# A change to a kernel

A Trainium2 kernel in raw Bass. Each change is traced through the code before it is run; then its result is given, and at the end why.

## The inputs

From the reference program:

~~~python
D_MODEL = 1024
BATCH = 1
SEQ = 512
DEPTH = 1
CHUNK = 64
D_MIX = D_MODEL
SSD_WIDTH = D_MIX // 2
ATTN_WIDTH = D_MIX - SSD_WIDTH
SSD_HEAD_DIM = 64
SSD_HEADS = SSD_WIDTH // SSD_HEAD_DIM
SSD_GROUPS = 2
SSD_HPG = SSD_HEADS // SSD_GROUPS
SSD_STATE = 128
SSD_CONV = 4
SSD_CHUNK = CHUNK
XBC_DIM = SSD_WIDTH + 2 * SSD_GROUPS * SSD_STATE
ATTN_HEAD_DIM = 64
ATTN_HEADS = ATTN_WIDTH // ATTN_HEAD_DIM
LEFT_CHUNKS = 8
BAND = (LEFT_CHUNKS + 1) * CHUNK
MAX_REL = 128
N_REL = 2 * MAX_REL + 1
FFN_DIM = 2816
FFN_CONV = 3
ADA_DIM = 6 * D_MODEL
IN_SIZES = (SSD_WIDTH, XBC_DIM, SSD_HEADS, ATTN_WIDTH, ATTN_WIDTH, ATTN_WIDTH)
IN_DIM = sum(IN_SIZES)
IN_SPLITS = [int(v) for v in np.cumsum(IN_SIZES)[:-1]]
EPS = 1e-6
N_HEADS_ATTN = 8
N_KV_HEADS = 2
HEAD_DIM_ATTN = 64
ATTN_GROUP = N_HEADS_ATTN // N_KV_HEADS
WINDOW = 128
ATTN_BLOCK = WINDOW
N_REL_BUCKETS = 32
REL_MAX_DISTANCE = 128
N_HEADS_MLSTM = 4
HEAD_DIM_MLSTM = 128
MLSTM_CHUNK = 64
CONV_WIDTH = 5
N_GROUPS = 4
def setup_inputs(seed=0):
    out = dict(first_inputs(seed))
    for name, value in second_inputs(seed + 1).items():
        if name != "x":
            out[name + "_2"] = value
    return out
def setup_inputs(seed=0):
    import zlib
    import numpy as np
    out = dict(_drawn_inputs(seed))
    spreads = {}
    factors = {'norm1_g_2': 2.852,
     'attn_q_gain_2': 8.0,
     'attn_k_gain_2': 8.0,
     'attn_sink_2': 8.0,
     'mlstm_conv_b_2': 62.773,
     'mlstm_out_gain_2': 24.881,
     'merge_b_2': 21.411,
     'b_router_expert_2': 15.778,
     'norm2_g_2': 8.0,
     'b_router_group_2': 6.636}
    for name, (base, spread) in spreads.items():
        noise = np.random.default_rng([zlib.crc32(name.encode()), seed]).standard_normal(out[name].shape)
        drawn = base * np.exp(spread * noise) if base else spread * noise
        out[name] = __import__('jax').numpy.asarray(drawn.astype(out[name].dtype))
    for name, factor in factors.items():
        out[name] = (out[name] * factor).astype(out[name].dtype)
    return out
~~~

## The kernel

This version passes the check below. Parts that the changes do not touch are left out, as marked.

~~~python
import math
from contextlib import ExitStack
import numpy as np
import concourse.bass as bass
from concourse import mybir
F32 = mybir.dt.float32
I32 = mybir.dt.int32
U32 = mybir.dt.uint32
ALU = mybir.AluOpType
ACT = mybir.ActivationFunctionType
AX = mybir.AxisListType.X
ds = bass.ds
P = 128
T = 512
NT = T // P
D = 1024
KD = D // P
# ... lines 18 to 27 left out
BUCKETS = 32
MH = 4
E = 32
EF = 512
CAP = 64
# ... lines 33 to 35 left out
COLS = {}
# ... lines 37 to 43 left out
ROWP = {}
# ... lines 45 to 50 left out
def bucket_runs():
    half, exact = BUCKETS // 2, BUCKETS // 4
# ... lines 53 to 57 left out
    runs, s = [], 0
# ... lines 59 to 63 left out
def two_blocks(nc, a, out, dbg=None, stop="end"):
    ctx = ExitStack()
    with ctx:
# ... lines 67 to 70 left out
        bank = [ctx.enter_context(nc.psum_tensor(f"bank{i}", [P, 512], F32)) for i in range(8)]
        SLOT = 4096
        ring = [sb(f"slot{i}", [P, SLOT]) for i in range(4)]
        upper = sb("upper", [P, 2 * SLOT])
        xT = sb("xT", [P, KD, T])
        hT = sb("hT", [P, KD, T])
        W = 16896
        arena = sb("arena", [P, W])
        cols = sb("cols", [P, NCOL])
        rows = sb("rows", [P, NROW])
        ident = sb("ident", [P, P])
        ones = sb("ones", [P, P])
        tri = sb("tri", [P, P])
        trib = sb("trib", [P, P])
        tris = sb("tris", [P, P])
        block1 = sb("block1", [P, P])
        fold = sb("fold", [P, 32])
        w_rt = sb("w_rt", [P, KD, 36])
# ... lines 89 to 96 left out
        def view(base, at, *shape):
            n = int(np.prod(shape))
            v = base[:, at:at + n]
            if len(shape) == 1:
                return v
            if len(shape) == 2:
                return v.rearrange("p (a b) -> p a b", b=shape[1])
            return v.rearrange("p (a b c) -> p a b c", b=shape[1], c=shape[2])
        sm_at = [0]
        def sm(*shape):
            at = sm_at[0]
# ... lines 108 to 110 left out
        def col(name, i=0, n=1):
            at, w = COLS[name]
            return cols[:, at + i:at + i + n]
        def row(name, i=0, n=None):
            at, w = ROWP[name]
# ... lines 116 to 163 left out
        sq2 = view(upper, 4096, 5, T)
        Wm2 = (view(arena, 0, NT, T), view(arena, 8240, NT, T))
        hm = view(upper, 6656, NT, P)
        rowv = view(arena, 3584, T)
# ... lines 168 to 174 stand in the diff
        pickb = view(arena, 8704, NT, P)
        wpick = view(arena, 9728, NT, P)
        pickO = (view(arena, 9728, NT, CAP), view(arena, 9984, NT, CAP))
        xsO = view(arena, 15936, KD, CAP)
# ... lines 179 to 181 left out
        sg = view(arena, 11264, EF)
        hE = view(arena, 11776, EF)
        ysb = view(arena, 12288, D)
        ws = [ring[0], ring[1], ring[2], ring[3], upper[:, 0:SLOT], upper[:, SLOT:2 * SLOT]]
        ws += [arena[:, SLOT:2 * SLOT], hT.rearrange("p k t -> p (k t)"), xT.rearrange("p k t -> p (k t)")]
        def slot(i, k, n):
            return ws[i][:, 0:k * n].rearrange("p (k n) -> p k n", n=n)
# ... lines 189 to 202 left out
        esk = sm(4)
        ssq = sm(4)
        rsq = sm(4)
# ... lines 206 to 214 left out
        one = sm(1)
# ... lines 216 to 223 left out
        names = """ld_cols ld_x ld_x2 sq_x ld_rows ld_small ld_tab e1_rdy bias1 bias2
        consts zeroed cact_rdy cwide_rdy ada_used ada_row ada_full mod_rdy h_part
        nsq nsum nvar nroot h_raw sq_part sq_sum
        dense_full act_free dve_free pads wide_full wide_row fold_full dt_raw
        s_full s_bias p_max p_exp p_norm pt_full pt_ev o_full o_ev
        conv_rdy conv_silu lx_rdy lx_exp alog_exp dta a_full a_rdy a_exp at_rdy e2_rdy row_var row_root
        xs_full xs_ev b_full b_ev cb_full cb_rdy r_full seg_rdy seg_exp mt_rdy xd_rdy y_full y_rdy y_sq y_nrm yt_full yt_ev h_upd
        up_full up_first up_g up_silu up_free up_seq up_sum up_s dn_full dn_free
# ... lines 232 to 240 stand in the diff
        gath = [sem(f"gathered{i}") for i in range(2)]
        owners, home = [], []
        def groups(n, who, banks=(0, 1, 2, 3)):
            first = len(owners)
            owners.extend(who[i % len(who)] for i in range(n))
            home.extend(banks[(first + i) % len(banks)] for i in range(n))
# ... lines 247 to 256 left out
        G_VA = groups(1, "V")
# ... lines 258 to 274 left out
        G_WO2 = groups(8, "V")
        def emptied(g):
            who = owners[g]
            return (S["act_free"] if who == "A" else S["dve_free"]), owners[:g + 1].count(who)
# ... lines 279 to 283 left out
        R = {}
# ... lines 285 to 297 left out
        slot_i = smi[:, 32:40]
# ... lines 299 to 302 left out
        mn = sb("mn", [P, 2 * P])
# ... lines 304 to 310 left out
        UPS = (0, 1, 5, 6, 3, 4, 2)
# ... lines 312 to 314 left out
        def up_quarter(u, p):
            at = UPS.index(p)
            return bank[4 * u + at // 2][:, (at % 2) * 256:(at % 2 + 1) * 256]
        XBANK = (0, 1, 2, 4)
        DIR = (slice(0, 4), slice(HD, HD + 4))
# ... lines 320 to 348 left out
        def _(sp):
            def load(tag, i, src, after=None):
                if after is not None:
                    sp.wait_ge(*after)
                sp.dma_start(ws[i][:, 0:src.shape[1]], src).then_inc(landed[i], 16)
                loads[i] += 1
                arrived[tag] = (landed[i], 16 * loads[i])
# ... lines 356 to 359 left out
            for n, name in enumerate(("ld_x", "ld_x2")):
                sp.dma_start(xT[:, 4 * n:4 * n + 4, :], x_in[:, 4 * n:4 * n + 4, :]).then_inc(S[name], 16)
# ... lines 362 to 386 left out
            if on("ffn"):
# ... lines 388 to 395 left out
                with sp.Fori(1, 5) as i:
                    for j in range(2):
                        sp.wait_ge(S["up_full"], i * 28 + (14 * j - 14))
                        sp.dma_start(ws[j][:, :], wu[ds(i * (2 * P) + j * P, P), :]).then_inc(landed[j], 16)
# ... lines 400 to 408 left out
            if on("ffn"):
                with sp.Fori(1, 4) as i:
                    for j in range(2):
                        sp.wait_ge(S["dn_full"], i * 2 + (j - 1))
                        sp.dma_start(ws[2 + j][:, 0:FFN], wd[ds(i * (2 * P) + j * P, P), :]).then_inc(landed[2 + j], 16)
# ... lines 414 to 420 left out
            if on("merge"):
# ... lines 422 to 427 left out
                load("wo2_0", 2, slab(a["w_out_2"], 0), dense(BA[7] + 1))
                load("wo2_1", 1, slab(a["w_out_2"], 1), dense(GM[3] + 1))
            if on("end"):
                wg, wu, wd = a["w_expert_gate_2"], a["w_expert_up_2"], a["w_expert_down_2"]
                def gate_of(e):
                    return wg[ds(e * P, P), :]
                def up_of(e):
# ... lines 435 to 453 stand in the diff
                        sp.dma_start(ws[7][:, :], up_of(e)).then_inc(S["ov_w"], 16)
                        sp.dma_start(ws[8][:, :], down_of(e)).then_inc(S["ov_w"], 16)
                        sp.wait_ge(S["ov_step"], i * OVS + 10)
# ... lines 457 to 466 stand in the diff
                    sp.wait_ge(S[used], i * 3 + (r // 6 + 1))
                    sp.dma_start(ws[at][:, :], of(i * 6 + (2 * ((r + 9) // 6) + (r + 9) % 2)))\
                      .then_inc(landed[at], 16)
                with sp.Fori(0, 4) as i:
# ... lines 471 to 474 left out
                for t in range(NT):
                    sp.wait_ge(S["comb"], LAST.index((t, 1)) + 1)
                    sp.dma_start(out[t * P:(t + 1) * P, :], xtok[:, t, :]).then_inc(S["out_st"], 16)
                sp.wait_ge(S["out_st"], 16 * NT)
            if dbg is not None:
                sp.wait_ge(S["vseq"], dbg["v"]) if dbg.get("v") else None
        @block.tensor
        def _(pe):
            def full_k(bk, lhs, rhs, n_k=KD, sl=None):
                dst = bank[bk][:, :] if sl is None else sl
# ... lines 485 to 489 left out
            def free(g):
                before = [i for i in range(g) if home[i] == home[g]]
                if before:
                    pe.wait_ge(*emptied(before[-1]))
            def feature(g, w, c0, src=None, parts=None):
                src = hT if src is None else src
# ... lines 496 to 500 left out
                ins.then_inc(S["dense_full"], 1)
            def token(g, w, t):
                free(g)
                full_k(home[g], lambda k: hT[:, k, t * P:(t + 1) * P], lambda k: w[:, k, :]).then_inc(S["dense_full"], 1)
# ... lines 505 to 538 left out
            def attention(items, first, q_of, k_of, v_of, nblk, pT, between, ready=None, room=None):
# ... lines 540 to 559 left out
                def values(j):
# ... lines 561 to 567 left out
                    dst = bank[2 + (x // 8) % 2]
# ... lines 569 to 632 left out
            if on("ssd"):
# ... lines 634 to 684 left out
                def cb(half):
# ... lines 686 to 690 left out
                    for c in range(2 * half, 2 * half + 2):
                        ch = slice(c * P, (c + 1) * P)
                        for g in range(2):
                            at = (c % 2) * 256 + g * P
# ... lines 695 to 697 left out
                def decays(c):
# ... lines 699 to 703 left out
                    for e in range(4):
                        for b, r in enumerate(ROWS8):
                            at = r.start + 4 * b + e
# ... lines 707 to 802 left out
            if on("ffn"):
# ... lines 804 to 807 left out
                def product(j, u, p):
                    w, sums = slot(j, KD, 512), Sw[j]
                    a_, g_ = slice(u * P, u * P + P), slice(256 + u * P, 256 + u * P + P)
                    lhs, rhs = ((w[:, 0:4, a_], h_quarter(0, 0)), (w[:, 4:8, a_], h_quarter(1, 0)),
# ... lines 812 to 866 left out
            if on("proj2"):
# ... lines 868 to 874 left out
                for t in range(NT):
                    ins = full_k(0, lambda k: hT[:, k, t * P:(t + 1) * P], lambda k: wkv[:, k, P:2 * P],
                                 sl=bank[home[G_VA]][:, t * P:(t + 1) * P])
# ... lines 878 to 901 left out
            if on("att2"):
# ... lines 903 to 940 left out
                def k2(h, k0, n):
                    po, kv = HD * (h % 2), h // 4
                    src = qaT[:, 4, :] if kv == h % 2 else kaS
# ... lines 944 to 962 left out
            if on("mlstm"):
# ... lines 964 to 997 left out
                pe.wait_ge(*emptied(G_OM + 2))
                pe.wait_ge(*emptied(G_OM + 3))
                pe.wait_ge(*emptied(G_MK))
                def spread(h):
                    if h:
                        pe.wait_ge(S["w_exp"], 8 * h)
                    for d in range(2):
                        at = DIR[d].start + h
# ... lines 1006 to 1014 left out
                def sums_of(x):
# ... lines 1016 to 1019 left out
                    for t in range(NT):
                        js = list(range(t + 1)) if d == 0 else list(range(t, NT))
                        dst = bank[2 + t // 2][:, (t % 2) * (P + 1):(t % 2 + 1) * (P + 1)]
# ... lines 1023 to 1026 left out
                def turn_head(h):
                    pe.wait_ge(S["hm_fin"], h + 1)
                    for half in range(2):
                        if h or half:
                            pe.wait_ge(S["hmt_ev"], 2 * h + half)
# ... lines 1032 to 1056 left out
            if on("merge"):
# ... lines 1058 to 1067 left out
                pe.wait_ge(S["hmt_ev"], 2 * MH)
                pe.wait_ge(S["w_rdy"], 32)
                come("wm")
                for m in range(KD):
                    for _ in branch(BM[m], slot(0, 4, D), m, ymT):
# ... lines 1073 to 1112 stand in the diff
                    for f in range(4):
                        k = 4 * (x % 2) + f
                        ins = pe.transpose(bank[XBANK[x % 4]][:, f * P:(f + 1) * P], xT[:, k, (x // 2) * P:(x // 2 + 1) * P],
                                           ident[:, :])
                    ins.then_inc(S["xk_full"], 1)
# ... lines 1118 to 1132 stand in the diff
                    return ins
                def pick_rows(x, n):
                    for f in range(4):
                        c = slice((4 * x + f) * P, (4 * x + f + 1) * P)
                        for t in range(NT):
                            ins = pe.matmul(bank[x][:, f * P:f * P + n], xtok[:, t, c], pick[:, t, 0:n],
                                            start=(t == 0), stop=(t == NT - 1))
                    ins.then_inc(S["xt_full"], 1)
                def turn_inner():
                    for f in range(4):
# ... lines 1143 to 1154 stand in the diff
                    else:
                        pe.wait_ge(S["pick_rdy"], E // 2 + 1)
                        for t in range(NT):
                            ins = pe.transpose(bank[5][:, t * P:(t + 1) * P], wpick[:, t, :], ident[:, :])
# ... lines 1159 to 1163 left out
                    for b in range(2):
                        pe.wait_ge(landed[at[4 + b][0]], at[4 + b][1])
                    pe.wait_ge(S["ht_ev"], p + 1)
# ... lines 1167 to 1172 left out
                pe.wait_ge(S["xk_ev"], 2 * NT)
                pe.wait_ge(S["ov_step"], 1)
                n_more = pe.value_load(smi[0:1, 40:41], min_val=0, max_val=OVB)
                def block_of(i):
                    with pe.If(n_more > i):
                        pe.wait_ge(S["ov_step"], i * OVS + 2)
# ... lines 1179 to 1182 left out
                        ins.then_inc(S["ov_step"], 1)
                        pe.wait_ge(S["ov_w"], i * 48 + 48)
                        pe.wait_ge(S["ov_step"], i * OVS + 4)
# ... lines 1186 to 1188 left out
                        ins.then_inc(S["ov_step"], 1)
                        pe.wait_ge(S["ov_step"], i * OVS + 7)
                        for f in range(4):
                            ins = pe.transpose(bank[4][:, f * P:(f + 1) * P], hE[:, f * P:(f + 1) * P], ident[:, :])
                        ins.then_inc(S["ov_step"], 1)
                        pe.wait_ge(S["ov_step"], i * OVS + 9)
                        w = slot(8, 4, D)
                        for half in range(2):
                            ins = full_k(0, lambda k: hET[:, k, 0:CAP], lambda k: w[:, k, half * 512:(half + 1) * 512], n_k=4,
                                         sl=bank[6 + half][0:CAP, :])
# ... lines 1199 to 1204 stand in the diff
                pick_rows(1, P)
                pair(0, [placed(0, c) for c in range(6)], first=True)
                with pe.Fori(0, 4) as i:
                    for q in range(1, 4):
# ... lines 1209 to 1211 left out
                pe.wait_ge(S["xt_ev"], E + 1)
                for n, (t, half) in enumerate(LAST):
                    pe.wait_ge(S["yy_ev"], E // 2 + half)
                    pe.matmul(bank[n][:, :], wpT[:, t, :], ysb[:, half * 512:(half + 1) * 512], start=True, stop=True)\
                      .then_inc(S["add_full"], 1)
        def bmid(v, n):
            return v.unsqueeze(1).to_broadcast([v.shape[0], n, v.shape[1]])
        def blast(v, n):
            return v.unsqueeze(len(v.shape)).to_broadcast(list(v.shape) + [n])
        @block.vector
        def _(ve):
            done = {n: 0 for n in S}
            def tell(ins, name):
                ins.then_inc(S[name], 1)
                done[name] += 1
                return done[name]
            def own(name):
                ve.wait_ge(S[name], done[name])
            def seq(ins):
                tell(ins, "vseq")
                own("vseq")
            def empty(g):
                dst, f = dest[g]
                ve.wait_ge(S["dense_full"], g + 1)
# ... lines 1236 to 1247 left out
            def squares_added(sq, m, part, last):
                ve.wait_ge(S["sq_part"], part)
                ins = ve.tensor_tensor(sq[:, 0, :], sq[:, 0, :], sq[:, m, :], ALU.add)
                if last:
                    tell(ins, "sq_sum")
                else:
                    seq(ins)
# ... lines 1255 to 1497 left out
            if on("ffn"):
# ... lines 1499 to 1513 left out
                t2, t3, t4 = Tq[:, 0:4, :], Tq[:, 4:8, :], Tq[:, 8:12, :]
# ... lines 1515 to 1517 left out
                def slab(n, j, after, nth):
                    sums = after is not None
                    for u in range(2):
                        at = n * 14 + ((8 if sums else 6) if u else 0)
                        q = [up_quarter(u, p) for p in range(7)]
                        def full(*ps):
# ... lines 1524 to 1562 left out
                        dst = actT[:, n * 2 + u, :] if isinstance(n, int) else actT.rearrange("p f t -> p (f t)")[:, ds(at_, T)]
# ... lines 1564 to 1676 left out
            if on("mlstm"):
# ... lines 1678 to 1686 left out
                def gated(m):
                    ve.wait_ge(*emptied(GA[m]))
                    ve.wait_ge(S["dense_full"], BA[m] + 1)
                    tell(ve.tensor_tensor(mgA[:, m, :], mgA[:, m, :], bank[home[BA[m]]][:, :], ALU.mult), "dve_free")
                ve.wait_ge(S["dense_full"], G_MK + 1)
# ... lines 1692 to 1699 left out
                for x in range(2 * MH):
# ... lines 1701 to 1731 left out
                    if d == 1:
# ... lines 1733 to 1735 left out
                        seq(ve.reciprocal(rsq, rsq))
                        for t in range(NT):
                            ins = ve.scalar_tensor_tensor(hm[:, t, :], hm[:, t, :], rsq[:, t:t + 1],
                                                          row("out_gain", h * P, P), ALU.mult, ALU.mult)
                        seq(ins)
                        ve.wait_ge(S["z_sig"], 1)
                        tell(ve.tensor_tensor(hm, hm, omtok[:, :, h * P:(h + 1) * P], ALU.mult), "hm_fin")
# ... lines 1743 to 1748 stand in the diff
                    ve.wait_ge(S["dense_full"], BM[m] + 1)
                    tell(ve.tensor_tensor(mg, mg, bank[home[BM[m]]][:, :], ALU.mult), "dve_free")
                    own("dve_free")
                    tell(ve.tensor_tensor(uT[:, m, :], mgA[:, m, :], mg, ALU.add), "u_rdy")
                for m in range(KD):
                    ve.wait_ge(S["dense_full"], G_WO2 + m + 1)
                    tell(ve.tensor_tensor(xT[:, m, :], bank[home[G_WO2 + m]][:, :], xT[:, m, :], ALU.add), "dve_free")
# ... lines 1756 to 1762 stand in the diff
                seq(ve.tensor_copy(R["io"], io_i))
                seq(ve.tensor_scalar(R["r4"], R["io"][:, 0:4], -1.0, 4.0, ALU.mult, ALU.add))
                seq(ve.tensor_scalar(R["g7"], R["io"][:, 0:7], float(CAP), float(CAP), ALU.mult, ALU.add))
                seq(ve.tensor_scalar(R["bs"], R["io"], -float(CAP), float(CAP * (E - 1)), ALU.mult, ALU.add))
                seq(ve.tensor_scalar(R["t1"], R["io"], float(CAP), None, ALU.mult))
# ... lines 1768 to 1787 stand in the diff
                own("lg_rdy")
                seq(ve.tensor_scalar(R["g1"], R["gs"], 0.0, None, ALU.is_equal))
                seq(ve.tensor_tensor(R["g1"], R["g1"], bmid(R["r4"], NT), ALU.mult))
                seq(ve.tensor_reduce(R["gx"], R["g1"], AX, ALU.max))
                seq(ve.tensor_tensor(R["g1"], R["g1"], blast(R["gx"], 4), ALU.is_equal))
# ... lines 1793 to 1802 left out
                tell(ve.tensor_tensor(R["d"], R["top"][:, :, 1], R["top"][:, :, 0], ALU.subtract), "top_rdy")
                io4 = bmid(R["io"], NT)
                seq(ve.tensor_tensor(R["oh1"], io4, R["ix"][:, :, 0:1].to_broadcast([P, NT, E]), ALU.is_equal))
# ... lines 1806 to 1832 stand in the diff
                            ins = ve.tensor_scalar(dst_[:, t, :], R["row"], R["sl"][:, b, t:t + 1], rsq[:, t:t + 1],
                                                   ALU.is_equal, ALU.mult)
                    ins.then_inc(S["pick_part"], 1)
                    ve.wait_ge(S["pick_part"], i * 2 + 1)
                    ve.tensor_tensor(pick, pick, pickb, ALU.add).then_inc(S["pick_rdy"], 1)
                    if weighted:
                        ve.wait_ge(S["pick_rdy"], i + 1)
                        for t in range(NT):
                            for b, dst_ in enumerate((wpick, pickb)):
                                ins = ve.tensor_scalar(dst_[:, t, :], R["row"], R["sl"][:, b, t:t + 1], wt[:, b, t:t + 1],
                                                       ALU.is_equal, ALU.mult)
                        ins.then_inc(S["pick_part"], 1)
# ... lines 1845 to 1850 stand in the diff
                picks(0)
                ve.memset(hE, 0.0)
                seq(ve.tensor_scalar(R["slo"], R["sl"], float(P - E * CAP), None, ALU.add))
            if on("end"):
                n2 = col("norm2", 0, 8)
                def rows_turned(p):
                    for x in range(2):
                        ve.wait_ge(S["xt_full"], p * 2 + (x + 1))
                        ve.tensor_tensor(xsT[:, 4 * x:4 * x + 4, :], bank[x][:, :].rearrange("p (f t) -> p f t", t=P),
                                         blast(n2[:, 4 * x:4 * x + 4], P), ALU.mult).then_inc(S["xt_ev"], 1)
                def pair(p, first, last):
                    ve.wait_ge(S["sil_rdy"], p + 1)
                    ve.wait_ge(S["uu_full"], p + 1)
                    if not first:
                        ve.wait_ge(S["ht_full"], p)
# ... lines 1866 to 1869 left out
                def block_of(i):
                    with ve.If(n_more > i):
                        ve.wait_ge(S["ov_step"], i * OVS + 1)
                        ve.tensor_scalar(R["be"][0:1, 1, :], R["cin"][0:1, :], 0.0, None, ALU.is_le).then_inc(S["ov_own"], 1)
                        ve.wait_ge(S["ov_own"], i * 5 + 1)
                        ve.tensor_reduce(R["bx"][0:1, 0:1], R["be"][0:1, 1, :], AX, ALU.add).then_inc(S["ov_own"], 1)
                        ve.wait_ge(S["ov_own"], i * 5 + 2)
                        ve.tensor_scalar(R["bx"][0:1, 0:1], R["bx"][0:1, 0:1], float(E - 1), None, ALU.min)\
                          .then_inc(S["ov_own"], 1)
                        ve.wait_ge(S["ov_own"], i * 5 + 3)
# ... lines 1880 to 1883 left out
                                ins = ve.tensor_scalar(pickO[b][:, t, :], R["row"][:, 0:CAP], R["slo"][:, b, t:t + 1],
                                                       rsq[:, t:t + 1], ALU.is_equal, ALU.mult)
                        ins.then_inc(S["ov_own"], 1)
                        ve.wait_ge(S["ov_own"], i * 5 + 4)
                        ve.tensor_scalar(R["slo"], R["slo"], float(-CAP), None, ALU.add).then_inc(S["ov_own"], 1)
                        ve.wait_ge(S["ov_own"], i * 5 + 5)
                        ve.tensor_tensor(pickO[0], pickO[0], pickO[1], ALU.add).then_inc(S["ov_step"], 1)
                        ve.wait_ge(S["ov_step"], i * OVS + 3)
# ... lines 1892 to 1895 left out
                        ins.then_inc(S["ov_step"], 1)
                        ve.wait_ge(S["ov_step"], i * OVS + 6)
                        ve.tensor_tensor(hE[0:CAP, :], sg[0:CAP, :], bank[3][0:CAP, :], ALU.mult).then_inc(S["ov_step"], 1)
# ... lines 1899 to 1902 left out
                ve.wait_ge(S["lg_exp"], 2)
# ... lines 1904 to 1924 left out
                for n, (t, half) in enumerate(LAST):
                    ve.wait_ge(S["add_full"], n + 1)
                    c = slice(half * 512, (half + 1) * 512)
                    tell(ve.tensor_tensor(xtok[:, t, c], xtok[:, t, c], bank[n][:, :], ALU.add), "comb")
        @block.scalar
        def _(ac):
            done = {n: 0 for n in S}
            def act(dst, src, f, name=None, **kw):
                ins = nc.scalar.activation(dst, src, f, **kw)
                if name:
                    ins.then_inc(S[name], 1)
                    done[name] += 1
            def own(name):
                ac.wait_ge(S[name], done[name])
            def empty(g, f=ACT.Copy):
                dst, fac = dest[g]
# ... lines 1941 to 2138 left out
            if on("att2"):
# ... lines 2140 to 2147 left out
                ac.wait_ge(S["zeroed"], 16 * (ROWS - (E - 2) * CAP) // P)
                attention(ATT2, NI, pr2, pr2T, True, between=taken)
                taken(NI)
            if on("mlstm"):
                def sigmoid(g, dst, b):
                    ac.wait_ge(S["dense_full"], g + 1)
# ... lines 2154 to 2167 left out
                def turned(h):
                    for half in range(2):
                        ac.wait_ge(S["hmt_full"], 2 * h + half + 1)
# ... lines 2171 to 2208 left out
                gate_m(5)
                turned(MH - 1)
                gate_m(6)
                gate_m(7)
# ... lines 2213 to 2226 stand in the diff
                    t, half = x // 2, slice((x % 2) * 512, (x % 2 + 1) * 512)
                    ac.wait_ge(S["xk_full"], x + 1)
                    if x == 4:
                        ac.wait_ge(S["lg_rdy"], 1)
                        act(R["ge"], R["gs"], ACT.Exp, "lg_exp")
                    act(xtok[:, t, half], bank[XBANK[x % 4]][:, :], ACT.Copy, "xk_ev")
                ac.wait_ge(S["top_rdy"], 1)
                act(R["ed"], R["d"], ACT.Exp, "lg_exp")
            if on("end"):
                def pair(p, first, last):
# ... lines 2237 to 2240 left out
                    if last:
                        ac.wait_ge(S["xt_full"], E + 1)
                        nc.scalar.activation(wpT.rearrange("p t s -> p (t s)"), bank[5][:, :], ACT.Copy).then_inc(S["xt_ev"], 1)
                    ac.wait_ge(S["ht_full"], p + 1)
                    nc.scalar.activation(hET.rearrange("p k r -> p (k r)"), bank[4][:, :], ACT.Copy).then_inc(S["ht_ev"], 1)
# ... lines 2246 to 2251 left out
                    nc.scalar.activation(ysb[:, 512:D], bank[7][:, :], ACT.Copy).then_inc(S["yy_ev"], 1)
# ... lines 2253 to 2255 left out
                ac.wait_ge(S["ov_step"], 1)
                n_more = ac.value_load(smi[0:1, 40:41], min_val=0, max_val=OVB)
                def block_of(i):
                    with ac.If(n_more > i):
                        ac.wait_ge(S["ov_step"], i * OVS + 5)
                        nc.scalar.activation(sg[0:CAP, :], bank[2][0:CAP, :], ACT.Silu).then_inc(S["ov_step"], 1)
                        ac.wait_ge(S["ov_step"], i * OVS + 8)
                        nc.scalar.activation(hET[:, :, 0:CAP], bank[4][:, :].rearrange("p (k r) -> p k r", r=P)[:, :, 0:CAP], ACT.Copy)\
                            .then_inc(S["ov_step"], 1)
                        ac.wait_ge(S["ov_step"], i * OVS + 10)
                        nc.scalar.activation(ysb[0:CAP, 0:512], bank[6][0:CAP, :], ACT.Copy)
                        nc.scalar.activation(ysb[0:CAP, 512:D], bank[7][0:CAP, :], ACT.Copy).then_inc(S["ov_step"], 1)
                        ac.wait_ge(S["ov_step"], i * OVS + 11)
                        ac.dma_start(ys_d[ds(i * CAP + E * CAP, CAP), :], ysb[0:CAP, :]).then_inc(S["ov_st"], 16)
                        ac.wait_ge(S["ov_st"], i * 16 + 16)
# ... lines 2271 to 2279 left out
        def _(po):
# ... lines 2281 to 2339 left out
def kernel(**inp):
# ... lines 2341 to 2343 left out
    one = {k: (v[0] if k not in ("x", "c", "final_norm_w", "rel_bias_table_2") else v) for k, v in x.items()}
    cvals = {
# ... lines 2346 to 2349 left out
        "norm2": one["norm2_g_2"], "q_gain": np.tile(one["attn_q_gain_2"], 2), "k_gain": np.tile(one["attn_k_gain_2"], 2),
# ... lines 2351 to 2387 left out
~~~

## The check

Each version is built for the chip and then run in the instruction-level simulator with its race detector on. The run must end, and the outputs must be finite and agree with the reference within bounds. A version can fail by a data race, a semaphore race, a deadlock, NaN or inf, wrong values, a read of memory that it has not written, or a refusal by the build. The simulator fills memory that was never written with NaN and refuses most reads of bytes that still belong to an earlier tile.

## Change 1, to the kernel above

~~~diff
--- before.py
+++ after.py
@@ -168,7 +168,7 @@
         uT = view(upper, 0, KD, T)
         mgA = view(arena, 10288, KD, T)
         mgM2 = (view(arena, 14384, 4, T), view(arena, 8240, 4, T))
-        sqr = view(arena, 4096, KD, T)
+        sqr = view(arena, 8704, KD, T)
         lgw = view(arena, 8192, T)
         xtok = view(arena, 0, NT, D)
         pick = view(arena, 8192, NT, P)
@@ -232,9 +232,9 @@
         gt_rdy vt_rdy scan_rdy m_rdy m_exp
         qsq qsum qvar qroot qn_rdy swapped ms_full u_full wd_rdy w_exp w_rdy n_full hm_rdy hm_sq hm_fin hmt_full hmt_ev
         u_rdy z_sig
-        xk_full xk_ev ss_full xg_rdy lw_ev lg_full lg_rdy lg_exp top_rdy oh_rdy rank_full
+        xk_full xk_ev ss_full wr_rdy lw_ev lg_full lg_rdy lg_exp top_rdy oh_rdy rank_full
         pick_part pick_rdy xt_full xt_ev g_full uu_full sil_rdy he_rdy yy_full yy_ev y_st
-        ht_full ht_ev ov_w ov_st ov_step ov_own ov_sp add_full comb out_st
+        ht_full ht_ev ov_w ov_back ov_st ov_step ov_own ov_sp add_full comb out_st
         vseq pseq""".split()
         S = {n: sem(n) for n in names}
         landed = [sem(f"landed{i}") for i in range(9)]
@@ -435,19 +435,22 @@
                     return wu[ds(e * P, P), :]
                 def down_of(e):
                     return wd[ds(e * P, P), :]
+                load("ring6", 6, gate_of(2), (S["hm_fin"], MH))
                 load(("eg", 1), 3, gate_of(1), dense(GM[7] + 1))
+                load("ring7", 7, gate_of(3))
                 load(("eg", 0), 0, gate_of(0), dense(BM[7] + 1))
                 load(("ed", 1), 5, down_of(1))
                 load(("ed", 0), 2, down_of(0), dense(G_WO2 + 4))
                 load(("eu", 0), 1, up_of(0), dense(G_WO2 + 8))
                 load(("eu", 1), 4, up_of(1))
-                sp.wait_ge(S["ss_full"], 1)
-                sp.wait_ge(S["lg_full"], 4)
-                sp.wait_ge(S["xk_full"], 2 * NT)
+                load("ring8", 8, up_of(2), (S["xk_full"], 2 * NT))
                 sp.wait_ge(S["ov_step"], 1)
                 n_more = sp.value_load(smi[0:1, 40:41], min_val=0, max_val=OVB)
                 def block_of(i):
                     with sp.If(n_more > i):
+                        if i == 0:
+                            for r in (6, 7, 8):
+                                sp.wait_ge(landed[r], 16)
                         sp.wait_ge(S["ov_step"], i * OVS + 2)
                         e = sp.value_load(smi[0:1, 41:42], min_val=0, max_val=E - 1)
                         sp.dma_start(ws[6][:, :], gate_of(e)).then_inc(S["ov_w"], 16)
@@ -457,10 +460,10 @@
                         sp.sem_inc(S["ov_sp"], 1)
                         if i + 1 < OVB:
                             block_of(i + 1)
+                        if i == 0:
+                            for r, src in ((6, gate_of(2)), (7, gate_of(3)), (8, up_of(2))):
+                                sp.dma_start(ws[r][:, :], src).then_inc(S["ov_back"], 16)
                 block_of(0)
-                load("ring6", 6, gate_of(2))
-                load("ring7", 7, gate_of(3))
-                load("ring8", 8, up_of(2))
                 def next_slab(i, r):
                     used, of = ("g_full", "uu_full", "yy_full")[r % 6 // 2], (gate_of, up_of, down_of)[(r + 9) % 6 // 2]
                     at = turn9[r % 9]
@@ -1073,40 +1076,54 @@
                         pass
                 pe.wait_ge(S["u_rdy"], KD)
                 def logits(k):
-                    pe.wait_ge(S["xg_rdy"], k + 2)
+                    if k == 0:
+                        pe.wait_ge(S["wr_rdy"], 1)
+                    pe.wait_ge(*emptied(G_WO2 + k + 1))
                     for b in range(2):
-                        ins = pe.matmul(bank[4][64 * b:64 * b + 36, :], w_rt[:, k + b, :], hT[:, k + b, :],
+                        ins = pe.matmul(bank[4][64 * b:64 * b + 36, :], w_rt[:, k + b, :], xT[:, k + b, :],
                                         start=(k == 0), stop=(k == 4))
                     if k == 4:
                         ins.then_inc(S["lg_full"], 1)
-                def logits_of(k, at):
-                    pe.wait_ge(S["xg_rdy"], k + 1)
+                def logits_of(k):
+                    pe.wait_ge(*emptied(G_WO2 + k))
                     for t in range(NT):
-                        ins = pe.matmul(bank[5][:, at + t * 36:at + (t + 1) * 36], hT[:, k, t * P:(t + 1) * P], w_rt[:, k, :],
-                                        start=True, stop=True)
-                    ins.then_inc(S["lg_full"], 1)
-                for m in range(KD):
+                        ins = pe.matmul(bank[6][:, t * 36:(t + 1) * 36], xT[:, k, t * P:(t + 1) * P], w_rt[:, k, :],
+                                        start=False, stop=(k == KD - 1))
+                    return ins
+                def squares_of(m):
+                    for t in range(NT):
+                        ins = pe.matmul(bank[7][:, 256 + t:257 + t], sqr[:, m, t * P:(t + 1) * P], ones[:, 0:1],
+                                        start=(m == 0), stop=(m == KD - 1))
+                    return ins
+                def gathered():
+                    pe.wait_ge(S["lw_ev"], 2)
+                    for t in range(NT):
+                        for b in range(2):
+                            r = slice(64 * b, 64 * b + 36)
+                            pe.matmul(bank[6][:, t * 36:(t + 1) * 36], lgw[r, t * P:(t + 1) * P], ident[r, r],
+                                      start=(b == 0), stop=False)
+                    logits_of(6)
+                    pe.wait_ge(S["sq_sum"], 4)
+                    squares_of(0)
+                for m in range(KD - 1):
                     i, c = m // 4, m % 4
                     if c == 0:
                         come(f"wo2_{i}")
                     feature(G_WO2 + m, slot((2, 1)[i], KD, 512), c * P, uT)
                     if m in (2, 4, 6):
                         logits(m - 2)
-                pe.wait_ge(S["lw_ev"], 2)
-                for t in range(NT):
-                    for b in range(2):
-                        r = slice(64 * b, 64 * b + 36)
-                        ins = pe.matmul(bank[6 + b][:, t * 36:(t + 1) * 36], lgw[r, t * P:(t + 1) * P], ident[r, r],
-                                        start=True, stop=True)
-                ins.then_inc(S["lg_full"], 1)
-                logits_of(6, 0)
+                g = G_WO2 + KD - 1
+                free(g)
+                for k in range(KD):
+                    if k == 6:
+                        gathered()
+                    ins = pe.matmul(bank[home[g]][:, :], slot(1, KD, 512)[:, k, 3 * P:4 * P], uT[:, k, :], start=(k == 0),
+                                    stop=(k == KD - 1))
+                ins.then_inc(S["dense_full"], 1)
             if on("route"):
-                pe.wait_ge(S["sq_sum"], 4)
-                for t in range(NT):
-                    ins = pe.matmul(bank[7][:, 256 + t:257 + t], sqr[:, 0, t * P:(t + 1) * P], ones[:, 0:1], start=True, stop=True)
-                ins.then_inc(S["ss_full"], 1)
-                logits_of(7, 144)
-                pe.wait_ge(*emptied(G_WO2 + 7))
+                logits_of(KD - 1).then_inc(S["lg_full"], 1)
+                pe.wait_ge(S["sq_part"], 4 * KD)
+                squares_of(KD - 1).then_inc(S["ss_full"], 1)
                 for x in range(2 * NT):
                     if x >= 4:
                         pe.wait_ge(S["xk_ev"], x - 3)
@@ -1118,15 +1135,23 @@
                 pe.wait_ge(S["oh_rdy"], 1)
                 oh = R["ohs"].rearrange("p t e -> p (t e)")
                 pe.matmul(bank[3][:, 0:NT * E], tris[:, :], oh, start=True, stop=True)
-                pe.matmul(bank[3][:, NT * E:2 * NT * E], ones[:, :], oh, start=True, stop=True).then_inc(S["rank_full"], 1)
+                for t in range(NT):
+                    pe.matmul(bank[3][:, NT * E:(NT + 1) * E], ones[:, :], oh[:, t * E:(t + 1) * E], start=(t == 0), stop=(t == NT - 1))
+                for t in range(1, NT):
+                    ins = pe.matmul(bank[3][:, t * E:NT * E], ones[:, :], oh[:, 0:(NT - t) * E], start=False, stop=True)
+                ins.then_inc(S["rank_full"], 1)
+                for _ in range(16):
+                    pe.matmul(bank[7][:, 0:P], ones[:, :], ident[:, :], start=True, stop=True)
             if on("end"):
                 base = [arrived[(n, b)][1] for b in range(2) for n in ("eg", "eu", "ed")]
                 base += [16] * 3
                 def placed(i, c):
                     at = turn9[c % 9]
                     return at, i * 32 + (base[at] + 16 * (c // 9))
-                def both_k(n_k, lhs, rhs, dst):
+                def both_k(n_k, lhs, rhs, dst, later=None):
                     for k in range(n_k):
+                        if later is not None and k == 4:
+                            pe.wait_ge(*later)
                         for b in range(2):
                             ins = pe.matmul(dst[b * CAP:(b + 1) * CAP, :], lhs(b, k), rhs(b, k), start=(k == 0),
                                             stop=(k == n_k - 1))
@@ -1143,12 +1168,13 @@
                         ins = pe.transpose(bank[4][:, f * P:(f + 1) * P], hE[:, f * P:(f + 1) * P], ident[:, :])
                     ins.then_inc(S["ht_full"], 1)
                 def pair(p, at, first=False, last=False):
-                    pe.wait_ge(S["xt_ev"], p * 2 + 2)
+                    pe.wait_ge(S["xt_ev"], p * 2 + 1)
                     for half, full in enumerate(("g_full", "uu_full")):
                         for b in range(2):
                             pe.wait_ge(landed[at[2 * half + b][0]], at[2 * half + b][1])
                         both_k(KD, lambda b, k: xsT[:, k, b * CAP:(b + 1) * CAP],
-                               lambda b, k: slot(at[2 * half + b][0], KD, EF)[:, k, :], bank[2 + half]).then_inc(S[full], 1)
+                               lambda b, k: slot(at[2 * half + b][0], KD, EF)[:, k, :], bank[2 + half],
+                               (S["xt_ev"], p * 2 + 2) if half == 0 else None).then_inc(S[full], 1)
                     if not last:
                         pe.wait_ge(S["pick_rdy"], p + 2)
                         pick_rows(0, P)
@@ -1199,6 +1225,8 @@
                         ins.then_inc(S["ov_step"], 1)
                         if i + 1 < OVB:
                             block_of(i + 1)
+                        if i == 0:
+                            pe.wait_ge(S["ov_back"], 48)
                 block_of(0)
                 pe.wait_ge(S["pick_rdy"], 1)
                 pick_rows(0, P)
@@ -1743,6 +1771,8 @@
                     for m in {2: (3,), 4: (4,)}.get(x, ()):
                         gated(m)
             if on("merge"):
+                ve.wait_ge(S["ld_small"], 32)
+                tell(ve.tensor_tensor(w_rt[:, :, :], w_rt[:, :, :], blast(col("norm2", 0, 8), 36), ALU.mult), "wr_rdy")
                 for m in range(KD):
                     mg = mgM2[m // 4][:, m % 4, :]
                     ve.wait_ge(*emptied(GM[m]))
@@ -1756,7 +1786,7 @@
                     if 2 <= m < KD - 1:
                         squares_added(sqr, m - 1, 3 * KD + m, False)
                     if m == KD - 2:
-                        squares_added(sqr, m, 3 * KD + m + 1, False)
+                        squares_added(sqr, m, 3 * KD + m + 1, True)
                         ve.wait_ge(S["lg_full"], 1)
                         tell(ve.tensor_copy(lgw[64:100, :], bank[4][64:100, :]), "lw_ev")
             if on("route"):
@@ -1768,20 +1798,13 @@
                 for b in range(P // E):
                     ins = ve.tensor_scalar(R["row"][:, b * E:(b + 1) * E], R["io"], float(b * E), None, ALU.add)
                 seq(ins)
-                ve.memset(R["fs"][:, 0, :], 0.0)
-                ve.wait_ge(S["lg_full"], 2)
-                seq(ve.tensor_copy(R["la"], bank[6][:, 0:NT * 36].rearrange("p (t e) -> p t e", e=36)))
-                seq(ve.tensor_tensor(R["la"], R["la"], bank[7][:, 0:NT * 36].rearrange("p (t e) -> p t e", e=36), ALU.add))
-                ve.wait_ge(S["lg_full"], 3)
-                seq(ve.tensor_tensor(R["la"], R["la"], bank[5][:, 0:NT * 36].rearrange("p (t e) -> p t e", e=36), ALU.add))
-                squares_added(sqr, KD - 1, 4 * KD, True)
+                seq(ve.memset(R["be"][:, 0, :], 0.0))
                 ve.wait_ge(S["ss_full"], 1)
                 tell(ve.tensor_scalar(rsq, bank[7][:, 256:256 + NT], 1.0 / D, EPS, ALU.mult, ALU.add), "row_var")
                 ve.wait_ge(S["row_root"], NT + MH + 1)
                 seq(ve.reciprocal(rsq, rsq))
-                ve.wait_ge(S["lg_full"], 4)
-                seq(ve.tensor_tensor(R["lg"], R["la"], bank[5][:, NT * 36:2 * NT * 36].rearrange("p (t e) -> p t e", e=36), ALU.add))
-                seq(ve.tensor_tensor(R["lg"], R["lg"], blast(rsq, 36), ALU.mult))
+                ve.wait_ge(S["lg_full"], 2)
+                seq(ve.tensor_tensor(R["lg"], bank[6][:, 0:NT * 36].rearrange("p (t e) -> p t e", e=36), blast(rsq, 36), ALU.mult))
                 seq(ve.tensor_tensor(R["lg"], R["lg"], bmid(row("b_router"), NT), ALU.add))
                 seq(ve.tensor_reduce(R["gm"], R["lg"][:, :, 0:4], AX, ALU.max))
                 tell(ve.tensor_tensor(R["gs"], R["lg"][:, :, 0:4], blast(R["gm"], 4), ALU.subtract), "lg_rdy")
@@ -1806,27 +1829,20 @@
                 seq(ve.tensor_tensor(R["oh2"], io4, R["ix"][:, :, 1:2].to_broadcast([P, NT, E]), ALU.is_equal))
                 tell(ve.tensor_tensor(R["ohs"], R["oh1"], R["oh2"], ALU.add), "oh_rdy")
                 ve.wait_ge(S["rank_full"], 1)
-                tot_ = bank[3][:, NT * E:2 * NT * E].rearrange("p (t e) -> p t e", e=E)
+                ranks = bank[3][:, 0:NT * E].rearrange("p (t e) -> p t e", e=E)
                 fs = R["fs"]
-                seq(ve.tensor_copy(fs[:, 1, :], tot_[:, 0, :]))
-                for t in (1, 2):
-                    seq(ve.tensor_tensor(fs[:, t + 1, :], fs[:, t, :], tot_[:, t, :], ALU.add))
-                seq(ve.tensor_tensor(R["ct"], fs[:, 3, :], tot_[:, 3, :], ALU.add))
-                seq(ve.tensor_tensor(R["cm"], blast(R["ct"], 7), bmid(R["g7"], E), ALU.is_gt))
+                seq(ve.tensor_tensor(R["cm"], blast(bank[3][:, NT * E:(NT + 1) * E], 7), bmid(R["g7"], E), ALU.is_gt))
                 seq(ve.tensor_reduce(R["nb"], R["cm"], AX, ALU.add))
-                seq(ve.tensor_scalar(R["be"][:, 0, :], R["nb"], 0.0, None, ALU.mult))
                 seq(ve.tensor_tensor_scan(R["cin"], R["nb"], R["be"][:, 0, :], 0.0, ALU.add, ALU.add))
                 tell(ve.tensor_copy(smi[0:1, 40:41], R["cin"][0:1, E - 1:E]), "ov_step")
-                seq(ve.tensor_tensor(R["rk"], fs, bank[3][:, 0:NT * E].rearrange("p (t e) -> p t e", e=E), ALU.add))
                 seq(ve.tensor_tensor(R["adj"], R["cin"], R["nb"], ALU.subtract))
                 seq(ve.scalar_tensor_tensor(R["adj"], R["adj"], float(CAP), R["bs"], ALU.mult, ALU.add))
-                seq(ve.scalar_tensor_tensor(R["t2"], R["rk"], float(CAP), bmid(R["adj"], NT), ALU.is_ge, ALU.mult))
-                seq(ve.tensor_tensor(R["rk"], R["rk"], bmid(R["t1"], NT), ALU.add))
+                ve.scalar_tensor_tensor(R["t2"], ranks, float(CAP), bmid(R["adj"], NT), ALU.is_ge, ALU.mult)
+                seq(ve.tensor_tensor(R["rk"], ranks, bmid(R["t1"], NT), ALU.add))
                 seq(ve.tensor_tensor(fs, R["rk"], R["t2"], ALU.add))
                 for b, oh in enumerate(("oh1", "oh2")):
                     seq(ve.tensor_tensor(R["t2"], R[oh], R["fs"], ALU.mult))
                     seq(ve.tensor_reduce(R["sl"][:, b, :], R["t2"], AX, ALU.add))
-                seq(ve.tensor_copy(slot_i, R["sl"].rearrange("p b t -> p (b t)")))
                 def picks(i, weighted=False):
                     for t in range(NT):
                         for b, dst_ in enumerate((pick, pickb)):
@@ -1845,6 +1861,8 @@
                         ve.wait_ge(S["pick_part"], i * 2 + 2)
                         ve.tensor_tensor(wpick, wpick, pickb, ALU.add).then_inc(S["pick_rdy"], 1)
                         return
+                    if isinstance(i, int) and i == 0:
+                        ve.tensor_copy(slot_i, R["sl"].rearrange("p b t -> p (b t)"))
                     ve.tensor_scalar(R["sl"], R["sl"], float(-P), None, ALU.add).then_inc(S["pick_part"], 1)
                     ve.wait_ge(S["pick_part"], i * 2 + 2)
                     ve.wait_ge(S["pick_rdy"], i + 1)
@@ -2213,14 +2231,11 @@
             if on("route"):
                 for m in range(KD):
                     ac.wait_ge(*emptied(G_WO2 + m))
-                    if m < KD - 1:
-                        act(hT[:, m, :], xT[:, m, :], ACT.Copy, "xg_rdy", scale=col("norm2", m))
                     act(sqr[:, m, :], xT[:, m, :], ACT.Square, "sq_part")
-                    if m == KD - 1:
-                        act(hT[:, m, :], xT[:, m, :], ACT.Copy, "xg_rdy", scale=col("norm2", m))
                     if m == KD - 2:
                         ac.wait_ge(S["lg_full"], 1)
                         act(lgw[0:36, :], bank[4][0:36, :], ACT.Copy, "lw_ev")
+                        act(esk, ones[:, 0:4], ACT.Sqrt)
                 ac.wait_ge(S["row_var"], NT + MH + 1)
                 act(rsq, rsq, ACT.Sqrt, "row_root")
                 for x in range(2 * NT):
~~~

### Trace

1. Hunks in order.
- `sqr` moves from arena 4096..8192 to 8704..12800.
- Semaphore `xg_rdy` becomes `wr_rdy`, and `ov_back` is new.
- SP preloads ring6 (arena 4096..8192), ring7 (`hT`) and ring8 (`xT`) early, waits for them in overflow block 0, and reloads them there on `ov_back`.
- PE: router logits now come straight from `xT`. Banks 6 and 7 hold accumulations that continue later, and `gathered` sits inside the last WO2 group.
- PE: ranks accumulate in bank 3, followed by 16 matmuls into bank 7.
- PE: `pair` waits on `xt_ev` in halves, and on `ov_back` 48 in block 0.
- DVE: `w_rt` is scaled by norm2, `sq_sum` is told at m=6, logits and ranks are read directly from PSUM, and `slot_i` is copied later.
- ACT: the `hT` copies go and a Sqrt into `esk` is added.

2. Does the new `sqr` overwrite live data? It overlaps `mgM2[1]` (8240..10288) and part of `mgA` (10288..14384). ACT writes `sqr[:, m]` after `emptied(G_WO2 + m)`. The DVE add behind that count follows every `u_rdy` instruction, because PE waits `u_rdy` KD and DVE runs its adds after that loop. The last readers of `mgA` and `mg` are finished. `lgw` ends at 8704, where `sqr` begins. `pickb` also starts at 8704, but DVE has passed `ss_full` by then.

3. Ring preloads. Ring7 is queued behind `dense(GM[7] + 1)`; BM reads `ymT`, WO2 reads `uT`, and the logits no longer touch `hT`. Ring8 waits `xk_full` 8. PE reaches those transposes after `logits_of(7)` and after `sq_part` 4*KD, so the ACT squares of `xT` are complete too. Ring6 waits `hm_fin` 4. The placement of `omtok` and `ymT` is in omitted lines, so no printed line decides ring6.

4. Overflow. With n_more = 0, the ring waits use base 16 for 6, 7 and 8, which the preloads supply. With n_more > 0, SP first waits each `landed` 16, overwrites under `ov_w`, then issues three DMAs, 3*16 = 48 on `ov_back`. PE waits 48 inside the same `i == 0` branch. The counts agree.

5. Can `gathered` deadlock? PE issues feature 6, then `logits(4)`, which gives `lg_full` 1. DVE at m=6 adds, runs the squares of 5 and 6 (`sq_part` 3*KD+7), tells `sq_sum` and then gives `lw_ev`. ACT at m=6 gives the other `lw_ev`. None of these needs group G_WO2+7, so PE resumes. If `sq_sum` stood at 3 before, 4 is this tell, just as the old wait of 4 expected. The open group is in `home[g]`, and default groups use banks 0..3, apart from 6 and 7.

6. Written bits in bank 7. `squares_of(0)` runs, for t = 0..3, a matmul to column 256+t with `start=(m == 0)`, so start is True each time. The Trainium skill's PSUM page says such a matmul clears the bits of the whole 2 KiB bank on the quadrants it writes, not just its own columns.
- t=0: clear the bank, write column 256, bit 256 set.
- t=1: clear the bank (bit 256 gone), bit 257 set.
- t=2: bit 258 only.
- t=3: bit 259 only.
All outputs span 128 partitions, so no quadrant separates them.

7. Then `squares_of(KD - 1)` has start False. Columns 256, 257 and 258 have clear bits, so each is overwritten with the squares of feature block 7. Column 259 accumulates correctly. Does anything between them set the bits? The rest of the last WO2 group goes to `home[g]`, and `logits_of(7)` goes to bank 6. Nothing does. `row_var` therefore sees about one eighth of the sum for 384 tokens, and `rsq` is about 2.8 times too large there for evenly spread features.

8. Bank 6, same question. In `gathered`, for each t, b=0 has start True and b=1 start False, so that pair sums correctly. But t=1's start clears the bits of columns 0..36, and so on. After t=3 only columns 108..144 keep their bits. `logits_of(6)` with `start=False` overwrites columns 0..108, dropping the logits of blocks 0..5. `logits_of(7)` then adds to block 6, whose bits are now set. Three quarters of the tokens get logits from features 768..1023 only. The replaced code used start True everywhere and added the parts on DVE, so it did not depend on these bits.

9. Bank 3. `tris` writes columns 0..128 with start True. The next matmul, columns 128..160 at t=0, also has start True and clears the bits of 0..128. The totals finish correctly, since t=1..3 find 128..160 set. The loop `bank[3][:, t * E:NT * E]` with start False then meets clear bits: t=1 overwrites columns 32..128, and t=2 and 3 accumulate. Tiles 1..3 lose their within-tile rank, so tokens of one expert in one tile share a slot.

10. Bank 4 for contrast: the two interleaved groups write partitions 0..36 and 64..100, in quadrants 0-1 and 2-3. They are independent. `both_k` separates its halves at partition 64 too.

11. Remaining operands. The `cm` instruction and both rank instructions have one PSUM input each. `t2` is issued without its own wait, but the following `seq` on `rk` and then on `fs` stand before its reader; `fs` is separated from `rk` by a wait. The constant zero row `R["be"][:, 0, :]` is memset before the scan. In `pair`, k=0..3 need the first `xt_ev` and k=4 waits for the second. DVE reads bank 7 after `ss_full`, and the dummy matmuls there follow `oh_rdy`, so no collision shows.

12. The `ld_small` value 32 depends on omitted loads. `wr_rdy` 1 does order the scaled `w_rt` before `logits(0)`, and PE's order covers the later reads.

13. Weighing. The fault of steps 6 to 9 occurs on every schedule, because PE writes in program order. It affects the norm factor, the routing logits and the ranks of most tokens. The overwritten values are finite, since all columns were written and a sum of squares plus EPS is positive. No wait depends on them in a way that fails to resolve. The forecast is finite outputs that disagree with the reference. The unseen placement behind ring6 and the treatment of bits outside a matmul's own columns remain the uncertainty.

Verdict before the run: it gives wrong values (chance of passing: 13 in 100).

### Result

The version failed with a data race.

~~~text
PsumBankConflict: PSUM bank conflict (core 0): PE WRITE(bank6) and the earlier PE WRITE(bank6) both use PSUM bank 6, partitions 0-31, and nothing orders them: the earlier instruction is PE instruction #2383 and engine PE is only synchronized with PE instructions through #2376. PSUM collision: two Tensor Engine matmuls from different row tiles (stationary operands at SBUF partitions 0 and 64, tiling mode 64x128) write the same PSUM bank quadrant (partitions 0-127 and 0-127) without ordering. The PE array runs different row tiles of one tiling mode concurrently; on trn2 this is NRT error 1004 (PSUM_COLLISION) at 4 or more fp32 columns per matmul and silently wrong sums at 1-2 columns.
Prior Instruction I-3323 :  PE Matmult wait:S[lw_ev]>=2 out=[dt.float32@bank6_set:[[512, 128], [1, 36]]] in=[dt.float32@ident_set:[[128, 36], [1, 36]], dt.float32@arena_set+8192:[[16896, 36], [1, 128]]] start_tensor_calc=True stop_tensor_calc=False tile_size=(64, 128) tile_position=(0, 0) 
Current Instruction I-3324 :  PE Matmult out=[dt.float32@bank6_set:[[512, 128], [1, 36]]] in=[dt.float32@ident_set+8256:[[128, 36], [1, 36]], dt.float32@arena_set+1089536:[[16896, 36], [1, 128]]] start_tensor_calc=False stop_tensor_calc=False tile_size=(64, 128) tile_position=(64, 0) 
~~~

## Trying a fix

In `gathered`, b=0 reads partitions 0-35 and b=1 partitions 64-99: two row tiles of mode 64x128, positions (0, 0) and (64, 0). Both write `bank[6][:, t * 36:(t + 1) * 36]`. The message names t=0: I-3324 collides with #2383 because PE is synchronized with itself only through #2376. The replaced code used `bank[6 + b]`; putting both into bank 6 set it off. A repair needs a PE completion wait between the halves, which keeps the sum in PSUM. The same instructions also carry the lost written-bits that steps 6, 8 and 9 found: a start clears the bank's bits. One zero product over all columns must open banks 6 and 7, and bank 3 must finish its totals before `tris`.

~~~diff
--- before.py
+++ after.py
@@ -233,5 +233,5 @@
         qsq qsum qvar qroot qn_rdy swapped ms_full u_full wd_rdy w_exp w_rdy n_full hm_rdy hm_sq hm_fin hmt_full hmt_ev
         u_rdy z_sig
-        xk_full xk_ev ss_full wr_rdy lw_ev lg_full lg_rdy lg_exp top_rdy oh_rdy rank_full
+        xk_full xk_ev ss_full wr_rdy lw_ev lw_low lg_full lg_rdy lg_exp top_rdy oh_rdy rank_full
         pick_part pick_rdy xt_full xt_ev g_full uu_full sil_rdy he_rdy yy_full yy_ev y_st
         ht_full ht_ev ov_w ov_back ov_st ov_step ov_own ov_sp add_full comb out_st
@@ -1094,16 +1094,24 @@
                     for t in range(NT):
                         ins = pe.matmul(bank[7][:, 256 + t:257 + t], sqr[:, m, t * P:(t + 1) * P], ones[:, 0:1],
-                                        start=(m == 0), stop=(m == KD - 1))
+                                        start=False, stop=(m == KD - 1))
                     return ins
                 def gathered():
+                    def zeros(dst, n):
+                        pe.matmul(dst, ident[0:64, :], ident[0:64, 64:65].to_broadcast([64, n]), start=True, stop=False)
+                    def half_of(b):
+                        r = slice(64 * b, 64 * b + 36)
+                        for t in range(NT):
+                            ins = pe.matmul(bank[6][:, t * 36:(t + 1) * 36], lgw[r, t * P:(t + 1) * P], ident[r, r],
+                                            start=False, stop=False)
+                        return ins
                     pe.wait_ge(S["lw_ev"], 2)
-                    for t in range(NT):
-                        for b in range(2):
-                            r = slice(64 * b, 64 * b + 36)
-                            pe.matmul(bank[6][:, t * 36:(t + 1) * 36], lgw[r, t * P:(t + 1) * P], ident[r, r],
-                                      start=(b == 0), stop=False)
+                    zeros(bank[6][:, 0:NT * 36], NT * 36)
+                    half_of(0).then_inc(S["lw_low"], 1)
+                    pe.wait_ge(S["sq_sum"], 4)
+                    zeros(bank[7][:, 256:256 + NT], NT)
+                    squares_of(0)
+                    pe.wait_ge(S["lw_low"], 1)
+                    half_of(1)
                     logits_of(6)
-                    pe.wait_ge(S["sq_sum"], 4)
-                    squares_of(0)
                 for m in range(KD - 1):
                     i, c = m // 4, m % 4
@@ -1135,7 +1143,7 @@
                 pe.wait_ge(S["oh_rdy"], 1)
                 oh = R["ohs"].rearrange("p t e -> p (t e)")
-                pe.matmul(bank[3][:, 0:NT * E], tris[:, :], oh, start=True, stop=True)
                 for t in range(NT):
                     pe.matmul(bank[3][:, NT * E:(NT + 1) * E], ones[:, :], oh[:, t * E:(t + 1) * E], start=(t == 0), stop=(t == NT - 1))
+                pe.matmul(bank[3][:, 0:NT * E], tris[:, :], oh, start=True, stop=False)
                 for t in range(1, NT):
                     ins = pe.matmul(bank[3][:, t * E:NT * E], ones[:, :], oh[:, 0:(NT - t) * E], start=False, stop=True)
~~~

`lw_low` reaches 1 when the last b=0 product completes, so the b=1 row tile starts with bank 6 quiet. The zero products share row tile (0, 0) with b=0 and set every column's bits, so all later sums add. Bank 3 no longer needs the totals' bits once `tris` starts. New risks are the zero-step moving operand and one more semaphore. The early preloads and the later `slot_i` copy depend on left-out lines and may hide another race. Chance of passing: 66 in 100.

The patched version stopped with an error in the simulator.

~~~text
RuntimeError: I-3348: start=False matmul into bank6 outside an open accumulation group in that PSUM bank (none started, already stopped, or the data belongs to another group): missing start=True?
~~~

### A second try, on top of the first

The first try's cause was right: the run passes both row tiles of `gathered` and stops later, so the row-tile collision is gone and the first patch fell short on the stop flags. Counted on from I-3323, I-3348 is likely the t=1 product of `logits_of(KD - 1)`: its t=0 product carries `stop=(k == KD - 1)`, true, and so closes the one accumulation group that the zero product opened in bank 6. The t=1 product with `start=False` then finds it already stopped. The repair here stops each shared group only at its last product. The same slip stands in `squares_of`, whose t=0 closes bank 7 at the last feature block, and in the bank 3 rank loop, whose t=1 stops before t=2 and t=3.

~~~diff
--- before.py
+++ after.py
@@ -1089,10 +1089,10 @@
                     for t in range(NT):
                         ins = pe.matmul(bank[6][:, t * 36:(t + 1) * 36], xT[:, k, t * P:(t + 1) * P], w_rt[:, k, :],
-                                        start=False, stop=(k == KD - 1))
+                                        start=False, stop=(k == KD - 1 and t == NT - 1))
                     return ins
                 def squares_of(m):
                     for t in range(NT):
                         ins = pe.matmul(bank[7][:, 256 + t:257 + t], sqr[:, m, t * P:(t + 1) * P], ones[:, 0:1],
-                                        start=False, stop=(m == KD - 1))
+                                        start=False, stop=(m == KD - 1 and t == NT - 1))
                     return ins
                 def gathered():
@@ -1147,5 +1147,5 @@
                 pe.matmul(bank[3][:, 0:NT * E], tris[:, :], oh, start=True, stop=False)
                 for t in range(1, NT):
-                    ins = pe.matmul(bank[3][:, t * E:NT * E], ones[:, :], oh[:, 0:(NT - t) * E], start=False, stop=True)
+                    ins = pe.matmul(bank[3][:, t * E:NT * E], ones[:, :], oh[:, 0:(NT - t) * E], start=False, stop=(t == NT - 1))
                 ins.then_inc(S["rank_full"], 1)
                 for _ in range(16):
~~~

Each of banks 6, 7 and 3 now has one group, opened by a product over every column that later products touch and stopped by the last of them, so no `start=False` product meets a closed group. The totals in bank 3 form their own finished group before `tris` starts. No count changes. The risk left is a race behind the early ring loads or the later `slot_i` copy, where readers stand in left-out lines. Chance of passing: 77 in 100.

The patched version passed the check.

The run confirms that the patched version passes; it was not run on a chip. The wait on `lw_low` cures the collision and gives up the overlap of the two row tiles, which is what was wrong. The bit repairs were not tested apart from the wait. The second try changed only the three stop flags, but they were not tested one by one, and the message names bank 6 alone. "A repair needs a PE completion wait", "must open banks 6 and 7" and "must finish its totals" are too strong. A bank for each half, as in the replaced code, also keeps the row tiles apart. By the zero-region rule, `start` True on just the first product in each bank would do on a chip. Of the lost bits, only those of step 8 lie in the colliding products, and bank 3 holds two groups, the totals and then the ranks.

## Why change 1 failed

The rule stands in the Trainium skill's PSUM page: different row tiles may not write one bank × quadrant together, and software must order them. Before the change, `bank[6 + b]` gave each row tile its own bank. A chip would meet it: the page gives error 1004 from 4 fp32 columns per matmul, and each has 36.

The second fault has two rules. By the same page, a start clears the bits of the whole bank on the quadrants written, so among sums open together there only the first product may clear. The simulator also refuses a `start=False` product once the group was stopped. On trn2 the page gives the last-matmul flag no observable effect, so a chip would not meet that refusal.

The trace in hindsight. Step 8 reached the faulty lines and went wrong. It said that "b=0 has start True and b=1 start False, so that pair sums correctly", which checks only the flags and takes it that two matmuls of one engine land in turn. `r = slice(64 * b, 64 * b + 36)` selects the contraction rows, hence the row tile. Step 8 credited the replaced code only with not depending on the bits. Step 10 looked at partition 64 on the output side, which is a column tile, and not at the operand side.

Steps 6, 8 and 9 found the clearing starts, which follow from the zero-region rule; their effect on the values was not run. The trace read `start` and passed over `stop`, on which the simulator halted after the first try. Step 11 also erred, without harm: the `fs` add is itself the reader of `t2`, so only the wait after `rk` stands before it. Step 13 ranked wrong values first, although the conflicting pair is issued before `squares_of(0)`.

To carry over. When a change lets several matmuls write one PSUM bank, compare the start partitions of the operands: different row tiles of one tiling mode writing one bank × quadrant need ordering, a bank for each, or one full-height matmul. Then check that, among accumulations open together in one bank × quadrant, only the first matmul has `start` True and, for the simulator, only the last has `stop` True.
